# Rework of the within-chunk decay matrices in the SSD part: order of exponential and direction select, and the bias tables behind them

A Trainium2 kernel in Tile, reviewed for correctness before it was run.

## The reference

~~~python
import math
import jax, jax.numpy as jnp
from jax import lax
import numpy as np
D_MODEL = 1024
BATCH = 1
SEQ = 512
DEPTH = 1
CTX_LEN = 256
GRID_W = 64
N_ATTN_HEADS = 16
QK_NOPE_DIM = 64
QK_ROPE_DIM = 32
V_HEAD_DIM = 64
Q_LORA_RANK = 384
KV_LORA_RANK = 256
ROPE_THETA = 10000.0
Q_BLOCK = 128
ATTN_SCALE = (QK_NOPE_DIM + QK_ROPE_DIM) ** -0.5
N_SSD_HEADS = 16
SSD_HEAD_DIM = 64
SSD_GROUPS = 2
HEADS_PER_GROUP = N_SSD_HEADS // SSD_GROUPS
SSD_STATE = 128
SSD_CONV = 5
SSD_CHUNK = 128
D_INNER = N_SSD_HEADS * SSD_HEAD_DIM
GN = SSD_GROUPS * SSD_STATE
XBC_WIDTH = D_INNER + 2 * GN
ATTN_WIDTH = N_ATTN_HEADS * V_HEAD_DIM
MIX_WIDTH = ATTN_WIDTH + D_INNER
D_FF = 2816
FFN_CONV = 3
N_MOD = 6
EPS = 1e-6
IN_SPLITS = (Q_LORA_RANK, KV_LORA_RANK, QK_ROPE_DIM, D_INNER, XBC_WIDTH, 2 * N_SSD_HEADS)
IN_WIDTH = sum(IN_SPLITS)
IN_OFFSETS = tuple(int(o) for o in np.cumsum(IN_SPLITS)[:-1])
kernel_name = "hybrid_mla_ssd_diffusion_layer"
def rms_norm(x, w):
    xf = x.astype(jnp.float32)
    y = xf * lax.rsqrt(jnp.mean(xf * xf, axis=-1, keepdims=True) + EPS)
    return (y * w.astype(jnp.float32)).astype(x.dtype)
def modulate(h, shift, scale):
    return h * (1 + scale) + shift
def in_split(h):
    return jnp.split(h, IN_OFFSETS, axis=-1)
def depthwise_conv(x, w, b):
    k = w.shape[0]
    out = lax.conv_general_dilated(
        x, w[:, None, :].astype(x.dtype), window_strides=(1,), padding=((k // 2, k // 2),),
        dimension_numbers=("NWC", "WIO", "NWC"), feature_group_count=x.shape[-1])
    return out + b
def axial_rope_tables(seq_len):
    n_rows = seq_len // GRID_W
    row = jnp.repeat(jnp.arange(n_rows), GRID_W).astype(jnp.float32)
    col = jnp.tile(jnp.arange(GRID_W), n_rows).astype(jnp.float32)
    axis_dim = QK_ROPE_DIM // 2
    inv_freq = ROPE_THETA ** (-jnp.arange(0, axis_dim, 2, dtype=jnp.float32) / axis_dim)
    ang_r = row[:, None] * inv_freq
    ang_c = col[:, None] * inv_freq
    ang = jnp.concatenate([ang_r, ang_r, ang_c, ang_c], axis=-1)
    return jnp.cos(ang), jnp.sin(ang)
def rotate_half_axial(x):
    def rh(t):
        a, b = jnp.split(t, 2, axis=-1)
        return jnp.concatenate([-b, a], axis=-1)
    xr, xc = jnp.split(x, 2, axis=-1)
    return jnp.concatenate([rh(xr), rh(xc)], axis=-1)
def apply_rope(x, cos, sin):
    xf = x.astype(jnp.float32)
    return (xf * cos + rotate_half_axial(xf) * sin).astype(x.dtype)
def mla_queries(cq, q_norm_w, w_q_up):
    b, l, _ = cq.shape
    q = (rms_norm(cq, q_norm_w) @ w_q_up).reshape(b, l, N_ATTN_HEADS, QK_NOPE_DIM + QK_ROPE_DIM)
    return q[..., :QK_NOPE_DIM], q[..., QK_NOPE_DIM:]
def mla_keys_values(ckv, kv_norm_w, w_kv_up):
    b, l, _ = ckv.shape
    kv = (rms_norm(ckv, kv_norm_w) @ w_kv_up).reshape(b, l, N_ATTN_HEADS, QK_NOPE_DIM + V_HEAD_DIM)
    return kv[..., :QK_NOPE_DIM], kv[..., QK_NOPE_DIM:]
def attend(q_nope, q_rope, k_nope, k_rope, v):
    s = (jnp.einsum("bqhd,bkhd->bhqk", q_nope, k_nope)
         + jnp.einsum("bqhr,bkr->bhqk", q_rope, k_rope)) * ATTN_SCALE
    p = jax.nn.softmax(s.astype(jnp.float32), axis=-1).astype(v.dtype)
    return jnp.einsum("bhqk,bkhd->bqhd", p, v)
def latent_attention(q_nope, q_rope, k_nope, k_rope, v):
    b, s, h, _ = q_nope.shape
    nb = s // Q_BLOCK
    def to_blocks(t):
        return jnp.moveaxis(t.reshape(b, nb, Q_BLOCK, *t.shape[2:]), 1, 0)
    out = lax.map(lambda qb: attend(qb[0], qb[1], k_nope, k_rope, v),
                  (to_blocks(q_nope), to_blocks(q_rope)))
    return jnp.moveaxis(out, 0, 1).reshape(b, s, h * V_HEAD_DIM)
def ssd_prepare(xbc, dt_raw, conv_w, conv_b, dt_bias):
    b, l, _ = xbc.shape
    xbc = jax.nn.silu(depthwise_conv(xbc, conv_w, conv_b))
    xs, bm, cm = jnp.split(xbc, [D_INNER, D_INNER + GN], axis=-1)
    xs = xs.reshape(b, l, SSD_GROUPS, HEADS_PER_GROUP, SSD_HEAD_DIM)
    bm = bm.reshape(b, l, SSD_GROUPS, SSD_STATE)
    cm = cm.reshape(b, l, SSD_GROUPS, SSD_STATE)
    dt = jax.nn.softplus(dt_raw.astype(jnp.float32).reshape(b, l, 2, SSD_GROUPS, HEADS_PER_GROUP)
                         + dt_bias.astype(jnp.float32).reshape(2, SSD_GROUPS, HEADS_PER_GROUP))
    return xs, bm, cm, dt
def segment_decay(cum):
    n = cum.shape[-1]
    diff = cum[..., :, None] - cum[..., None, :]
    mask = jnp.tril(jnp.ones((n, n), dtype=bool))
    return jnp.exp(jnp.where(mask, diff, -jnp.inf))
def ssd_states(xh, dt, A, bm, cm, init_state):
    b, l, g, e, p = xh.shape
    nc = l // SSD_CHUNK
    xd = (xh * dt[..., None]).reshape(b, nc, SSD_CHUNK, g, e, p)
    a_cum = jnp.cumsum(jnp.moveaxis((dt * A).reshape(b, nc, SSD_CHUNK, g, e), 2, -1), axis=-1)
    bc = bm.reshape(b, nc, SSD_CHUNK, g, -1)
    cc = cm.reshape(b, nc, SSD_CHUNK, g, -1)
    decay_to_end = jnp.exp(a_cum[..., -1:] - a_cum)
    chunk_states = jnp.einsum("bclgn,bcgel,bclgep->bcgepn", bc, decay_to_end, xd)
    states = jnp.concatenate([init_state[:, None], chunk_states], axis=1)
    chunk_cum = jnp.cumsum(jnp.pad(a_cum[..., -1], ((0, 0), (1, 0), (0, 0), (0, 0))), axis=1)
    decay_chunks = segment_decay(jnp.moveaxis(chunk_cum, 1, -1))
    states = jnp.einsum("bgezc,bcgepn->bzgepn", decay_chunks, states)
    return (xd, a_cum, bc, cc), states[:, :-1], states[:, -1]
def ssd_output(pieces, entering_states):
    xd, a_cum, bc, cc = pieces
    within = segment_decay(a_cum)
    cb = jnp.einsum("bclgn,bcsgn->bcgls", cc, bc)
    y_diag = jnp.einsum("bcgls,bcgels,bcsgep->bclgep", cb, within, xd)
    y_off = jnp.einsum("bclgn,bcgepn,bcgel->bclgep", cc, entering_states, jnp.exp(a_cum))
    b, nc, q, g, e, p = y_diag.shape
    return (y_diag + y_off).reshape(b, nc * q, g, e, p)
def ssd_finish(y, xs, z, d_skip, norm_w):
    b, l = y.shape[:2]
    y = y + d_skip.reshape(SSD_GROUPS, HEADS_PER_GROUP, 1) * xs
    y = y.reshape(b, l, D_INNER).astype(z.dtype)
    return rms_norm(y * jax.nn.silu(z), norm_w)
def conv_glu(h, w_up, conv_w, conv_b, w_down):
    gate, val = jnp.split(h @ w_up, 2, axis=-1)
    gate = depthwise_conv(gate, conv_w, conv_b)
    return (jax.nn.gelu(gate, approximate=False) * val) @ w_down
def setup_inputs(seed: int = 0) -> dict:
    key = jax.random.key(seed)
    ks = jax.random.split(key, 32)
    f32 = jnp.float32
    L = DEPTH
    def dense(k, shape, fan_in):
        return jax.random.normal(k, shape, f32) * fan_in ** -0.5
    def gain(k, shape):
        return 1.0 + 0.1 * jax.random.normal(k, shape, f32)
    def bias(k, shape):
        return 0.02 * jax.random.normal(k, shape, f32)
    dt0 = jnp.exp(jax.random.uniform(ks[15], (L, 2, N_SSD_HEADS), f32, math.log(1e-3), math.log(1e-1)))
    return {
        "x": jax.random.normal(ks[0], (BATCH, SEQ, D_MODEL), f32),
        "c": jax.random.normal(ks[1], (BATCH, D_MODEL), f32),
        "ctx": jax.random.normal(ks[2], (BATCH, CTX_LEN, D_MODEL), f32),
        "c_ctx": jax.random.normal(ks[3], (D_MODEL,), f32),
        "w_mod": dense(ks[4], (L, D_MODEL, N_MOD * D_MODEL), D_MODEL),
        "b_mod": bias(ks[5], (L, N_MOD * D_MODEL)),
        "mix_pre_norm": gain(ks[6], (L, D_MODEL)),
        "mix_post_norm": gain(ks[7], (L, D_MODEL)),
        "w_in": dense(ks[8], (L, D_MODEL, IN_WIDTH), D_MODEL),
        "q_norm": gain(ks[9], (L, Q_LORA_RANK)),
        "w_q_up": dense(ks[10], (L, Q_LORA_RANK, N_ATTN_HEADS * (QK_NOPE_DIM + QK_ROPE_DIM)), Q_LORA_RANK),
        "kv_norm": gain(ks[11], (L, KV_LORA_RANK)),
        "w_kv_up": dense(ks[12], (L, KV_LORA_RANK, N_ATTN_HEADS * (QK_NOPE_DIM + V_HEAD_DIM)), KV_LORA_RANK),
        "ssd_conv_w": dense(ks[13], (L, SSD_CONV, XBC_WIDTH), SSD_CONV),
        "ssd_conv_b": bias(ks[14], (L, XBC_WIDTH)),
        "ssd_a_log": jnp.log(jax.random.uniform(ks[16], (L, 2, N_SSD_HEADS), f32, 1.0, 16.0)),
        "ssd_dt_bias": dt0 + jnp.log(-jnp.expm1(-dt0)),
        "ssd_d": gain(ks[17], (L, N_SSD_HEADS)),
        "ssd_norm": gain(ks[18], (L, D_INNER)),
        "w_out": dense(ks[19], (L, MIX_WIDTH, D_MODEL), MIX_WIDTH),
        "ffn_pre_norm": gain(ks[20], (L, D_MODEL)),
        "ffn_post_norm": gain(ks[21], (L, D_MODEL)),
        "w_up": dense(ks[22], (L, D_MODEL, 2 * D_FF), D_MODEL),
        "ffn_conv_w": dense(ks[23], (L, FFN_CONV, D_FF), FFN_CONV),
        "ffn_conv_b": bias(ks[24], (L, D_FF)),
        "w_down": dense(ks[25], (L, D_FF, D_MODEL), D_FF),
    }
def reference(x, c, ctx, c_ctx, w_mod, b_mod, mix_pre_norm, mix_post_norm, w_in, q_norm, w_q_up,
              kv_norm, w_kv_up, ssd_conv_w, ssd_conv_b, ssd_a_log, ssd_dt_bias, ssd_d, ssd_norm, w_out,
              ffn_pre_norm, ffn_post_norm, w_up, ffn_conv_w, ffn_conv_b, w_down):
    bsz, seq, _ = x.shape
    cos, sin = axial_rope_tables(seq)
    cos_q, sin_q = cos[:, None, :], sin[:, None, :]
    def flip(t):
        return jnp.flip(t, axis=1)
    for l in range(DEPTH):
        last = l == DEPTH - 1
        mod_x = jnp.split((jax.nn.silu(c) @ w_mod[l] + b_mod[l])[:, None, :], N_MOD, axis=-1)
        mod_c = jnp.split((jax.nn.silu(c_ctx) @ w_mod[l] + b_mod[l])[None, None, :], N_MOD, axis=-1)
        cq_x, ckv_x, kr_x, z_x, xbc_x, dt_x = in_split(
            modulate(rms_norm(x, mix_pre_norm[l]), mod_x[0], mod_x[1]) @ w_in[l])
        cq_c, ckv_c, kr_c, z_c, xbc_c, dt_c = in_split(
            modulate(rms_norm(ctx, mix_pre_norm[l]), mod_c[0], mod_c[1]) @ w_in[l])
        q_nope_x, q_rope_x = mla_queries(cq_x, q_norm[l], w_q_up[l])
        q_rope_x = apply_rope(q_rope_x, cos_q, sin_q)
        k_nope_x, v_x = mla_keys_values(ckv_x, kv_norm[l], w_kv_up[l])
        k_rope_x = apply_rope(kr_x, cos, sin)
        k_nope_c, v_c = mla_keys_values(ckv_c, kv_norm[l], w_kv_up[l])
        attn_x = latent_attention(q_nope_x, q_rope_x,
                                  jnp.concatenate([k_nope_c, k_nope_x], axis=1),
                                  jnp.concatenate([kr_c, k_rope_x], axis=1),
                                  jnp.concatenate([v_c, v_x], axis=1))
        A = -jnp.exp(ssd_a_log[l].astype(jnp.float32)).reshape(2, SSD_GROUPS, HEADS_PER_GROUP)
        xs_x, b_x, c_x, dtv_x = ssd_prepare(xbc_x, dt_x, ssd_conv_w[l], ssd_conv_b[l], ssd_dt_bias[l])
        xs_c, b_c, c_c, dtv_c = ssd_prepare(xbc_c, dt_c, ssd_conv_w[l], ssd_conv_b[l], ssd_dt_bias[l])
        zero_state = jnp.zeros((bsz, SSD_GROUPS, HEADS_PER_GROUP, SSD_HEAD_DIM, SSD_STATE), xs_x.dtype)
        st_cf = ssd_states(xs_c, dtv_c[:, :, 0], A[0], b_c, c_c, zero_state)
        st_cb = ssd_states(flip(xs_c), flip(dtv_c[:, :, 1]), A[1], flip(b_c), flip(c_c), zero_state)
        st_xf = ssd_states(xs_x, dtv_x[:, :, 0], A[0], b_x, c_x, st_cf[2])
        st_xb = ssd_states(flip(xs_x), flip(dtv_x[:, :, 1]), A[1], flip(b_x), flip(c_x), st_cb[2])
        y_x = ssd_output(st_xf[0], st_xf[1]) + flip(ssd_output(st_xb[0], st_xb[1]))
        ssd_x = ssd_finish(y_x, xs_x, z_x, ssd_d[l], ssd_norm[l])
        mix_x = jnp.concatenate([attn_x, ssd_x], axis=-1) @ w_out[l]
        x = x + mod_x[2] * rms_norm(mix_x, mix_post_norm[l])
        if not last:
            q_nope_c, q_rope_c = mla_queries(cq_c, q_norm[l], w_q_up[l])
            attn_c = attend(q_nope_c, q_rope_c, k_nope_c, kr_c, v_c).reshape(bsz, -1, ATTN_WIDTH)
            y_c = ssd_output(st_cf[0], st_cf[1]) + flip(ssd_output(st_cb[0], st_cb[1]))
            ssd_c = ssd_finish(y_c, xs_c, z_c, ssd_d[l], ssd_norm[l])
            mix_c = jnp.concatenate([attn_c, ssd_c], axis=-1) @ w_out[l]
            ctx = ctx + mod_c[2] * rms_norm(mix_c, mix_post_norm[l])
            ffn_c = conv_glu(modulate(rms_norm(ctx, ffn_pre_norm[l]), mod_c[3], mod_c[4]),
                             w_up[l], ffn_conv_w[l], ffn_conv_b[l], w_down[l])
            ctx = ctx + mod_c[5] * rms_norm(ffn_c, ffn_post_norm[l])
        ffn_x = conv_glu(modulate(rms_norm(x, ffn_pre_norm[l]), mod_x[3], mod_x[4]),
                         w_up[l], ffn_conv_w[l], ffn_conv_b[l], w_down[l])
        x = x + mod_x[5] * rms_norm(ffn_x, ffn_post_norm[l])
    return x
_drawn_inputs = setup_inputs
def setup_inputs(seed=0):
    import zlib
    import numpy as np
    out = dict(_drawn_inputs(seed))
    spreads = {}
    factors = {'q_norm': 8.0,
     'kv_norm': 2.895,
     'ssd_conv_b': 14.63,
     'ssd_d': 27.823,
     'ffn_conv_b': 8.0,
     'ssd_norm': 2.955}
    for name, (base, spread) in spreads.items():
        noise = np.random.default_rng([zlib.crc32(name.encode()), seed]).standard_normal(out[name].shape)
        drawn = base * np.exp(spread * noise) if base else spread * noise
        out[name] = __import__('jax').numpy.asarray(drawn.astype(out[name].dtype))
    for name, factor in factors.items():
        out[name] = (out[name] * factor).astype(out[name].dtype)
    return out
~~~

## The kernel before

This version passed the check below.

Parts that the change does not touch are left out, as marked.

~~~python
import collections
import heapq
import math
from contextlib import ExitStack
import numpy as np
import concourse.bass as bass
import concourse.tile as tile
from concourse import mybir
F32 = mybir.dt.float32
F32R = mybir.dt.float32r
AF = mybir.ActivationFunctionType
ALU = mybir.AluOpType
AX = mybir.AxisListType
PSUM = bass.MemoryType.PSUM
P = 128
D = 1024
S = 512
CT = 256
T = S + CT
KD = D // P
NH = 16
NPAIR = NH // 2
NKT = T // P
NX = S // P
DFF = 2816
NF = DFF // P
EPS = 1e-6
SCALE = (64 + 32) ** -0.5
GRID_W = 64
PRM = {}
# ... lines 31 to 36 left out
NPRM = _o
CST = {}
# ... lines 39 to 42 left out
NCST = _o
def constants():
# ... lines 45 to 62 left out
    put("cos", np.tile(np.cos(ang).T, (8, 1)))
    put("sin", np.where(i[:, None] < 64, -1, 1) * np.tile(np.sin(ang).T, (8, 1)))
    put("sel", np.tile(np.eye(32), (2, 1)))
    return c
UNITS, EDGE, MARGIN = 212, 168, 2500
STEP = {1: 1, 2: 2, 3: 4, 4: 4}
ON_PE = 2, 4, 6
BLOCKS = 0, 2, 1, 4, 3, 6, 5, 7
IDLE = 22, 26, 22
WIDE = 64
PACE = 1.25
class Memory:
    def __init__(self, pool, plan=None):
        self.pool, self.plan, self.pieces, self.blocks = pool, plan, [], {}
    def get(self, at, shape, dt=F32):
        n = int(np.prod(shape[1:]))
        i = len(self.pieces)
        if self.plan is None:
            v = self.pool.tile([P, n], dt, name=f"piece{i}", tag=f"piece{i}", bufs=1)[: shape[0], :]
        else:
            (b, o), new = divmod(self.plan[i][0], 4), self.plan[i][1]
            if new:
                self.blocks[b] = self.pool.tile([P, 1024], dt, name=f"block{b}_{i}", tag=f"block{b}", bufs=1)
# ... lines 86 to 91 left out
class Banks:
    def __init__(self, pool):
        self.all = pool.tile([P, 4096], F32, name="banks", tag="banks", bufs=1)
# ... lines 95 to 109 left out
ENGINES = ("PE", "DVE", "Activation", "Pool", "SP")
WAITS = {("Activation", "Activation"): 75, ("Activation", "DVE"): 142, ("Activation", "PE"): 271, ("Activation", "Pool"): 170,
# ... lines 112 to 114 left out
AHEAD = 40000
DMA_START, DMA_WAIT, DMA_AHEAD, DMA_ALONE, RUN, FLYING, DMA_FULL, DMA_FILLS = 650, 910, 3000, 0.8, 80, 8, 600, 40000
def engine_of(x):
    return str(x.engine).split(".")[-1]
TABLE, TICK, WARM, BEGIN = 1340, 10240 / 3, 3060, 570
# ... lines 120 to 160 left out
def table(x):
    return {AF.Tanh: 0, AF.Exp: 0, AF.Ln: 1, AF.Gelu: 2}.get(getattr(x, "func", None))
def rows_used(x):
    if engine_of(x) != "PE":
# ... lines 165 to 390 left out
def build(nc, tc, ctx, a, out, dbg=None, places=None):
    mm = nc.tensor.matmul
    act = nc.scalar.activation
    V, G = nc.vector, nc.gpsimd
    cp = ctx.enter_context(tc.tile_pool(name="cp", bufs=1))
    sl = Memory(ctx.enter_context(tc.tile_pool(name="sl", bufs=1)), places)
    bk = Banks(ctx.enter_context(tc.tile_pool(name="pp", bufs=1, space=PSUM)))
# ... lines 398 to 400 left out
    def c_(shape, name, dt=F32):
        return cp.tile(list(shape), dt, name=name, tag=name, bufs=1)
# ... lines 403 to 412 left out
    def split(hi, lo, src, lo_eng=None):
        act(hi, src, AF.Copy)
        (lo_eng or V).tensor_tensor(out=lo, in0=src, in1=hi, op=ALU.subtract)
    def weight(src, width=1024, lo_eng=None):
        tw = t2 if width <= 512 else t4
# ... lines 418 to 520 left out
    def modulated(k, xt, rB, pr, md, aa, hi, lo):
# ... lines 522 to 527 left out
        for h in pieces:
            V.scalar_tensor_tensor(out=xt[:, h], in0=xt[:, h], scalar=a_, in1=(rB if k else pr)[:, h], op0=ALU.mult, op1=ALU.mult)
            act(hi[:, h], xt[:, h], AF.Identity, bias=b_)
        if not k:
            pfree(pr)
        V.scalar_tensor_tensor(out=lo, in0=xt, scalar=b_, in1=hi, op0=ALU.add, op1=ALU.subtract)
    warm, pw = t2(dt=F32R), pget("s")
    G.memset(warm[:, :256].bitcast(F32), 0.0)
# ... lines 536 to 562 left out
    gate = nc.dram_tensor("gate_rows", (2, NX, P, 512), F32, kind="Internal").ap()
# ... lines 564 to 611 left out
    pfree(*zb)
    ctt = [t4(P, 4, CT) for _ in range(2)]
    for i in range(2):
        load(ctt[i], a["ct"][:, 4 * i : 4 * i + 4, :])
    rC, pr, *_ = token_scale([ctt[i // 2][:, i % 2 * 2 : i % 2 * 2 + 2, :] for i in range(4)], CT, {0: V}, "a")
    hcp = [t4(P, 2, 2, CT, dt=F32R) for _ in range(4)]
    for k in range(KD):
        if k not in ON_PE:
            moddot(kept[k][1], csc, modc[:, 8 + k : 9 + k])
            moddot(kept[k][0], csc, modc[:, k : k + 1])
        modulated(k, ctt[k // 4][:, k % 4, :], rC, pr, modc, scx, hcp[k // 2][:, k % 2, 0, :], hcp[k // 2][:, k % 2, 1, :])
    bk.cut(a=[two(0), two(2)], b=[bank(4), bank(5)], s=[bank(6), bank(7)], m=[])
    def gemm_T(wf, nk, cols, parts=((0, 0), (0, 1), (1, 0))):
        for k in range(nk):
            for pt in parts:
                for po, xf in cols:
                    mm(po, lhsT=wf(k, pt[0]), rhs=xf(k, pt[1]), start=(k == 0 and pt == parts[0]),
                       stop=(k == nk - 1 and pt == parts[-1]))
    hxv = lambda k, p_: hx[k][:, p_, :]
    hcv = lambda k, p_: hcp[k // 2][:, k % 2, p_, :]
    both = lambda pm: ((pm[:, :S], hxv), (pm[:, S:T], hcv))
    blk = lambda w: (lambda k, p_: w[p_][:, k * P : (k + 1) * P])
    load(cst[:, P + 32 :], a["cst"][:, P + 32 : 2 * P + 32])
    for name, w, get in (("trif", 256, t2), ("cos", 1024, t4)):
        tables.append((CST[name][0], get(P, w)))
        load(tables[-1][1], a["cst"][:, tables[-1][0] : tables[-1][0] + w])
    cwh, cbh = c_([P, 60], "cwh"), c_([P, 12], "cbh")
    V.tensor_scalar(out=cwh, in0=R("cw", 0, 60), scalar1=0.5, scalar2=None, op0=ALU.mult)
    V.tensor_scalar(out=cbh, in0=R("cb", 0, 12), scalar1=0.5, scalar2=None, op0=ALU.mult)
    xs, bn, bct = [None] * 2, [None] * 2, [None] * 2
    def xbc(m):
        w = weight(a["wxbc"][m])
        g = (m % 8) // 4 if m < 8 else m % 2
        pm = pget("a")
        gemm_T(blk(w), KD, both(pm) if m < 10 else ((pm[:, :S], hxv),))
        st = t4(P, T)
        for o, n in ((0, S), (S, CT))[: 2 if m < 10 else 1]:
            act(st[:, o : o + n], pm[:, o : o + n], AF.Identity, scale=cwh[:, m * 5 + 2 : m * 5 + 3], bias=cbh[:, m : m + 1])
            for j in (0, 1, 3, 4):
                d = j - 2
                lo, hi = o + max(0, -d), o + n - max(0, d)
                V.scalar_tensor_tensor(out=st[:, lo:hi], in0=pm[:, lo + d : hi + d], scalar=cwh[:, m * 5 + j : m * 5 + j + 1],
                                       in1=st[:, lo:hi], op0=ALU.mult, op1=ALU.add)
        pfree(pm)
        th = t4(P, T)
        n = T if m < 10 else S
        act(th[:, :n], st[:, :n], AF.Tanh)
        if m >= 10:
            bct[g] = t4(P, 2, S)
            V.scalar_tensor_tensor(out=bct[g][:, 1, :], in0=th[:, :S], scalar=1.0, in1=st[:, :S], op0=ALU.add, op1=ALU.mult)
            return
        V.scalar_tensor_tensor(out=st, in0=th, scalar=1.0, in1=st, op0=ALU.add, op1=ALU.mult)
        tx, tc_ = pget("b"), pget("b")
        for c in range(NKT):
            o = (c if c < NX else c - NX) * P
            nc.tensor.transpose((tx if c < NX else tc_)[:, o : o + P], st[:, c * P : (c + 1) * P], ident)
        if m < 8:
            if m % 4 == 0:
                xs[g] = [t4(P, 2, 512) for _ in range(3)]
            o = (m % 4) * P
            for i in range(3):
                src = tx[:, i * 256 : i * 256 + 256] if i < 2 else tc_[:, :256]
                act(xs[g][i][:, :, o : o + P], src.rearrange("p (c n) -> p c n", c=2), AF.Copy)
        else:
            bn[g] = t4(P, NKT, P, dt=F32R), t4(P, NKT, P, dt=F32R)
            act(bct[g][:, 0, :], st[:, :S], AF.Copy)
            for src, o, n in ((tx, 0, NX), (tc_[:, :CT], NX, 2)):
                split(bn[g][0][:, o : o + n], bn[g][1][:, o : o + n], src.rearrange("p (c n) -> p c n", c=n))
        pfree(tx, tc_)
    def latent(wn, nm, width, nrm, extra):
        rawt = []
        for m in range(nm):
            w = weight(a[wn][m])
            pm = pget("a")
            gemm_T(blk(w), KD, both(pm) if width == T else ((pm[:, :S], hxv),))
            rawt.append(t4(P, T) if width == T else t2())
            act(rawt[m], pm[:, :width], AF.Copy)
            pfree(pm)
            yield 8 if width == T else 5
        n_, nt = nm * P, width // P
        ssum = None
        for m in range(nm):
            sq = t4(P, T) if width == T else t2()
            act(sq, rawt[m], AF.Square)
            if ssum is None:
                ssum = sq
            else:
                G.tensor_tensor(out=ssum, in0=ssum, in1=sq, op=ALU.add)
        pS = pget("b")
        for i in range(nt):
            mm(pS[:, i : i + 1], lhsT=ssum[:, i * P : (i + 1) * P], rhs=ones[:, :1], start=True, stop=True)
        ss = small(f"ss{nt}", nt)
        V.tensor_scalar(out=ss, in0=pS[:, :nt], scalar1=n_ * EPS, scalar2=None, op0=ALU.add)
        pfree(pS)
        rb = pget("a")
        rows_of(rb, rsqrt(ss, nt), nt)
        yield 1
        g = c_([P, nm], "lg" + wn)
        V.tensor_scalar(out=g, in0=R(nrm, 0, nm), scalar1=math.sqrt(n_) * extra, scalar2=None, op0=ALU.mult)
        for m in range(nm):
            V.scalar_tensor_tensor(out=rawt[m], in0=rawt[m], scalar=g[:, m : m + 1], in1=rb[:, :width], op0=ALU.mult,
                                   op1=ALU.mult)
        pfree(rb)
        for m in range(nm):
            tx_ = t4(P, 2, S, dt=F32R)
            split(tx_[:, 0, :], tx_[:, 1, :], rawt[m][:, :S])
            (kvx if width == T else cq).append(tx_)
            if width == T:
                if m == 0:
                    kvc.append(t4(P, 2, 2, CT, dt=F32R))
                split(kvc[0][:, m, 0, :], kvc[0][:, m, 1, :], rawt[m][:, S:])
        yield 1
    kvx, kvc, cq = [], [], []
    for m in (10, 11):
        xbc(m)
    run(latent("wcq", 3, S, "qn", SCALE))
    hd_ = c_([P, 80], "hd")
    load(hd_, a["hd"].to_broadcast([P, 80]))
    dsk, dtb, alog = hd_[:, :16], hd_[:, 16:48], hd_[:, 48:]
    raw = t2()
    load(raw, a["wkd"])
    wkd = t4(P, KD, 2, 64, dt=F32R)
    split(wkd[:, :, 0, :], wkd[:, :, 1, :], raw.rearrange("p (k m) -> p k m", k=KD))
    pm = pget("a")
    gemm_T(lambda k, p_: wkd[:, k, :, :].rearrange("p s m -> p (s m)"), KD, both(pm), parts=((0, 0), (0, 1)))
    kdl, kd = t4(64, T), t4(64, T)
    act(kdl, pm[64:128, :T], AF.Copy)
    V.tensor_tensor(out=kd, in0=pm[:64, :T], in1=kdl, op=ALU.add)
    pfree(pm)
    for m in (8, 0, 1, 2, 3):
        xbc(m)
    xsc = lambda g, c: xs[g][c // 2][:, c % 2, :]
    pr = pget("b")
    mm(pr[:64, :S], lhsT=C("rot")[:64, :64], rhs=kd[:, :S], start=True, stop=True)
    kc, ks = t2(64, S), t2(64, S)
    V.tensor_tensor(out=kc[32:64], in0=kd[32:64, :S], in1=C("cos")[32:64], op=ALU.mult)
    V.tensor_tensor(out=ks[32:64], in0=pr[32:64, :S], in1=C("sin")[32:64], op=ALU.mult)
    pfree(pr)
    V.tensor_tensor(out=kd[32:64, :S], in0=kc[32:64], in1=ks[32:64], op=ALU.add)
    krx, krc = t4(96, 2, S, dt=F32R), t2(96, 2, CT, dt=F32R)
    for t in (krx, krc):
        G.memset(t[64:96].bitcast(F32), 0.0)
    split(krx[32:64, 0, :], krx[32:64, 1, :], kd[32:64, :S])
    split(krc[32:64, 0, :], krc[32:64, 1, :], kd[32:64, S:])
    tp = pget("b")
    for c in range(NKT):
        nc.tensor.transpose(tp[:, c * 32 : (c + 1) * 32], kd[:32, c * P : (c + 1) * P], ident[:32, :32])
    chunked = lambda t, o, n: t[:, o : o + n * 32].rearrange("p (c h) -> p c h", h=32)
    every = lambda t, n=32: t[:, :n].unsqueeze(1).to_broadcast([P, NKT, n])
    soft = t4(P, 960)
    sv, se, su, sl_, sm = (chunked(soft, 192 * n, NKT) for n in range(5))
    V.tensor_tensor(out=sv, in0=tp[:, :192].rearrange("p (c h) -> p c h", h=32), in1=every(dtb), op=ALU.add)
    pfree(tp)
    V.scalar_tensor_tensor(out=se, in0=sv, scalar=-1.0, in1=sv, op0=ALU.mult, op1=ALU.max)
    act(se, se, AF.Exp, scale=-1.0)
    V.tensor_scalar(out=su, in0=se, scalar1=1.0, scalar2=None, op0=ALU.add)
    act(sl_, su, AF.Ln)
    V.tensor_scalar(out=su, in0=su, scalar1=-1.0, scalar2=None, op0=ALU.add)
    V.tensor_scalar(out=sm, in0=su, scalar1=0.0, scalar2=None, op0=ALU.is_equal)
    V.tensor_tensor(out=sl_, in0=sl_, in1=sm, op=ALU.add)
    V.tensor_tensor(out=su, in0=su, in1=sm, op=ALU.add)
    V.reciprocal(out=su, in_=su)
    V.tensor_tensor(out=sl_, in0=sl_, in1=su, op=ALU.mult)
    V.tensor_tensor(out=sl_, in0=sl_, in1=se, op=ALU.mult)
    V.scalar_tensor_tensor(out=sl_, in0=sv, scalar=0.0, in1=sl_, op0=ALU.max, op1=ALU.add)
    V.tensor_scalar(out=sl_, in0=sl_, scalar1=1e-37, scalar2=None, op0=ALU.max)
    ssd5, ssd3 = t4(P, 960), t2()
    aF, aB, lnd, cum, nb = (chunked(ssd5, 192 * n, NKT) for n in range(5))
    sw, Dt, E = chunked(ssd3, 0, NKT), chunked(ssd3, 192, NKT), chunked(ssd3, 384, NX)
    G.memset(aF, 0.0)
    G.memset(aB, 0.0)
    act(alog, alog, AF.Exp)
    for t, o in ((aF, 0), (aB, 16)):
        V.scalar_tensor_tensor(out=t[:, :, o : o + 16], in0=sl_[:, :, o : o + 16], scalar=-1.0,
                               in1=every(alog[:, o:], 16), op0=ALU.mult, op1=ALU.mult)
    act(lnd, sl_, AF.Ln)
    fl = lambda t: t.rearrange("p c h -> p (c h)")
    pc, pt_ = pget("s"), pget("s")
    mm(pc[:, :192], lhsT=C("trif"), rhs=fl(aF), start=True, stop=False)
    mm(pc[:, :192], lhsT=C("trib"), rhs=fl(aB), start=False, stop=True)
    mm(pt_[:, :192], lhsT=ones, rhs=fl(aF), start=True, stop=False)
    mm(pt_[:, :192], lhsT=ones, rhs=fl(aB), start=False, stop=True)
    V.tensor_copy(fl(cum), pc[:, :192])
    V.tensor_tensor(out=nb, in0=lnd, in1=cum, op=ALU.subtract)
    V.tensor_tensor(out=fl(sw), in0=pt_[:, :192], in1=fl(nb), op=ALU.add)
    act(fl(sw), fl(sw), AF.Exp)
    act(fl(Dt), pt_[:, :192], AF.Exp)
    act(fl(E), fl(cum[:, :NX, :]), AF.Exp)
    pfree(pc, pt_)
    cbias = t2()
    nbd, skip = (cbias[:, o : o + 64].rearrange("p (c h) -> p c h", h=16) for o in (0, 64))
    dtb_ = sl_
    V.tensor_tensor(out=nbd, in0=nb[:, :NX, :16], in1=nb[:, :NX, 16:], op=ALU.subtract)
    chl = t2(P, S, dt=F32R)
    G.memset(chl[64:].bitcast(F32), 0.0)
    pq = pget("s")
    for c in range(NX):
        mm(pq[:32, c * P : (c + 1) * P], lhsT=aF[:, c, :], rhs=C("trif"), start=True, stop=False)
        mm(pq[:32, c * P : (c + 1) * P], lhsT=aB[:, c, :], rhs=C("trib"), start=False, stop=True)
    act(chl[:32], pq[:32], AF.Copy)
    V.tensor_tensor(out=chl[32:64], in0=pq[:32], in1=chl[:32], op=ALU.subtract)
    pfree(pq)
    dump("cum", fl(cum))
    def rest_of_in():
        for m in (9, 4, 5, 6, 7):
            if m == 6:
                yield from latent("wckv", 2, T, "kvn", 1.0)
            xbc(m)
            yield 8 if m < 10 else 5
    def bc(ap, n):
        return ap.unsqueeze(len(ap.shape)).to_broadcast(list(ap.shape) + [n])
    h8 = lambda ap: ap.rearrange("p (h q) -> p h q", h=8)
    y = []
    sooner = C("trib").bitcast(mybir.dt.int32).unsqueeze(1).to_broadcast([P, 2, P])
    cbd = c_([P, 2 * NX], "cbd")
    ysq = c_([P, 2 * NX], "ysq")
    def ssd(g):
        hd = lambda t, c, dir_: t[:, c, dir_ * 16 + g * 8 : dir_ * 16 + g * 8 + 8]
        BT, CTt = bct[g][:, 0, :], bct[g][:, 1, :]
        gs = slice(g * 512, g * 512 + 512)
        cp_ = t4(P, 2, S, dt=F32R)
        split(cp_[:, 0, :], cp_[:, 1, :], CTt)
        cbt, dg = t2(), t2()
        pcb = pget("s")
        for c in range(NX):
            mm(pcb[:, c * P : (c + 1) * P], lhsT=BT[:, c * P : (c + 1) * P], rhs=CTt[:, c * P : (c + 1) * P],
               start=True, stop=True)
        act(cbt, pcb, AF.Copy)
        pfree(pcb)
        G.tensor_tensor(out=dg.rearrange("p (c n) -> p c n", c=NX), in0=cbt.rearrange("p (c n) -> p c n", c=NX),
                        in1=ident.unsqueeze(1).to_broadcast([P, NX, P]), op=ALU.mult)
        V.reduce_sum(cbd[:, g * NX : g * NX + NX], dg.rearrange("p (c n) -> p c n", c=NX), axis=AX.X)
        for c in range(NX):
            V.scalar_tensor_tensor(out=skip[:, c, g * 8 : g * 8 + 8], in0=dtb_[:, c, g * 8 : g * 8 + 8],
                                   scalar=cbd[:, g * NX + c : g * NX + c + 1], in1=dsk[:, g * 8 : g * 8 + 8], op0=ALU.mult,
                                   op1=ALU.add)
        yield 1
        entering = [[None] * NX for _ in range(2)]
        steps = {0: [4, 5, 0, 1, 2, 3], 1: [5, 4, 3, 2, 1, 0]}
        state = [None, None]
        for n in range(6):
            for dir_ in range(2):
                c = steps[dir_][n]
                if n >= 2:
                    entering[dir_][c] = state[dir_]
                if n == 5:
                    continue
                new, xw = t2(), t2()
                G.tensor_tensor(out=h8(xw), in0=h8(xsc(g, c)), in1=bc(hd(sw, c, dir_), 64), op=ALU.mult)
                xwp = t2(P, 512, dt=F32R), t2(P, 512, dt=F32R)
                split(*xwp, xw, V)
                pS = pget("s")
                for part, (i, j) in enumerate(((0, 0), (1, 0), (0, 1))):
                    mm(pS, lhsT=bn[g][i][:, c, :], rhs=xwp[j], start=part == 0, stop=part == 2)
                if n == 0:
                    act(new, pS, AF.Copy)
                else:
                    G.tensor_tensor(out=h8(new), in0=h8(state[dir_]), in1=bc(hd(Dt, c, dir_), 64), op=ALU.mult)
                    V.tensor_tensor(out=new, in0=pS, in1=new, op=ALU.add)
                pfree(pS)
                state[dir_] = new
                yield 2.5
        for cp2 in range(2):
            M = [t4(P, 4, 256) for _ in range(2)]
            for e in range(8):
                h = g * 8 + e
                pdf = pget("s")
                for dir_ in range(2):
                    mm(pdf[:, dir_ * 256 : dir_ * 256 + 256],
                       lhsT=sel[:, dir_ * 16 + h : dir_ * 16 + h + 1].to_broadcast([P, P]),
                       rhs=chl[:, cp2 * 256 : cp2 * 256 + 256], start=True, stop=True)
                df, at = t2(P, 2, P), slice(cp2 * 256, cp2 * 256 + 256)
                for j in range(2):
                    V.tensor_scalar(out=df[:, j, :], in0=pdf[:, j * P : (j + 1) * P], scalar1=nbd[:, cp2 * 2 + j, h : h + 1],
                                    scalar2=None, op0=ALU.add)
                V.copy_predicated(df, sooner, pdf[:, 256:].rearrange("p (c n) -> p c n", c=2))
                pfree(pdf)
                for j in range(2):
                    act(df[:, j, :], df[:, j, :], AF.Exp, bias=nb[:, cp2 * 2 + j, 16 + h : 17 + h])
                G.tensor_tensor(out=M[e // 4][:, e % 4, :], in0=df.rearrange("p c n -> p (c n)"), in1=cbt[:, at], op=ALU.mult)
                yield 1.5
            for j in range(2):
                c = cp2 * 2 + j
                ya = t2()
                G.tensor_tensor(out=h8(ya), in0=h8(xsc(g, c)), in1=bc(skip[:, c, g * 8 : g * 8 + 8], 64), op=ALU.mult)
                for dir_ in range(2):
                    pO = pget("s")
                    ep = t2(P, 512, dt=F32R), t2(P, 512, dt=F32R)
                    split(*ep, entering[dir_][c], V)
                    for part, (i, j_) in enumerate(((0, 0), (1, 0), (0, 1))):
                        mm(pO, lhsT=cp_[:, i, c * P : (c + 1) * P], rhs=ep[j_], start=part == 0, stop=part == 2)
                    to = t2()
                    V.tensor_tensor(out=h8(to), in0=h8(pO), in1=bc(hd(E, c, dir_), 64), op=ALU.mult)
                    pfree(pO)
                    G.tensor_tensor(out=ya, in0=ya, in1=to, op=ALU.add)
                yield 3
                yd = pget("s")
                for e in range(8):
                    mm(yd[:, e * 64 : e * 64 + 64], lhsT=M[e // 4][:, e % 4, j * P : (j + 1) * P],
                       rhs=xsc(g, c)[:, e * 64 : e * 64 + 64], start=True, stop=True)
                V.tensor_tensor(out=ya, in0=yd, in1=ya, op=ALU.add)
                pfree(yd)
                if not g:
                    y.append(t4())
                zl = t2()
                load(zl, gate[g, c])
                G.tensor_tensor(out=y[c][:, gs], in0=zl, in1=ya, op=ALU.mult)
                act(ya, y[c][:, gs], AF.Square, accum_out=ysq[:, g * NX + c : g * NX + c + 1])
                yield 2.5
    yT = []
    def ssd_finish():
        for c in range(NX):
            V.scalar_tensor_tensor(out=ysq[:, c : c + 1], in0=ysq[:, c : c + 1], scalar=4 * D * EPS,
                                   in1=ysq[:, NX + c : NX + c + 1], op0=ALU.add, op1=ALU.add)
            r = rsqrt(ysq[:, c : c + 1], 1)
            V.tensor_scalar(out=r, in0=r, scalar1=math.sqrt(D), scalar2=None, op0=ALU.mult)
            if c % 2:
                act(y[c], y[c], AF.Copy, scale=r)
            else:
                V.tensor_scalar(out=y[c], in0=y[c], scalar1=r, scalar2=None, op0=ALU.mult)
            yield 2
        for k in range(KD):
            tp = pget("s")
            for c in range(NX):
                nc.tensor.transpose(tp[:, c * P : (c + 1) * P], y[c][:, k * P : (k + 1) * P], ident)
            if k % 2 == 0:
                yT.append(t4(P, 2, S))
            act(yT[k // 2][:, k % 2, :], tp, AF.Copy, scale=R("ssdn", k))
            pfree(tp)
            yield 1
        for k in range(KD):
            dump(f"yT{k}", yT[k // 2][:, k % 2, :])
    kvt = lambda k, p_, i: kvx[k][:, p_, i * P : (i + 1) * P] if i < NX else kvc[0][:, k, p_, (i - NX) * P : (i - NX + 1) * P]
    cqv = lambda k, p_: cq[k][:, p_, :]
    attn = []
    r32 = lambda ap: ap.bitcast(F32)
    vN, rope, ready = {}, {}, {}
    def project(hp):
        if hp % 4 == 0:
            vN[hp // 4] = vn = [t4(P, 2, 512) for _ in range(3)]
            wv = [weight(a["wv"][hp // 4, k], 512, G) for k in range(2)]
            for i in range(NKT):
                pm = pget("p")
                for k in range(2):
                    for xp, wp in ((0, 0), (0, 1), (1, 0)):
                        mm(pm, lhsT=kvt(k, xp, i), rhs=wv[k][wp], start=(k == 0 and wp == 0 and xp == 0),
                           stop=(k == 1 and xp == 1))
                act(vn[i // 2][:, i % 2, :], pm, AF.Copy)
                pfree(pm)
                yield 1.3
        if hp % 2 == 0:
            wr_ = weight(a["wqr"][hp // 2], 384, G)
            pq = pget("p")
            gemm_T(blk(wr_), 3, ((pq, cqv),))
            qr, qsn = t2(), t2()
            act(qr, pq, AF.Copy)
            for to, of in ((slice(0, 64), slice(64, 128)), (slice(64, 128), slice(0, 64))):
                V.tensor_tensor(out=qsn[to], in0=pq[of], in1=C("sin")[to], op=ALU.mult)
            pfree(pq)
            G.tensor_tensor(out=qr, in0=qr, in1=C("cos"), op=ALU.mult)
            G.tensor_tensor(out=qr, in0=qr, in1=qsn, op=ALU.add)
            rope[hp // 2] = qrs = t4(P, 2, S, dt=F32R)
            split(qrs[:, 0, :], qrs[:, 1, :], qr)
            yield 3
        qrs = rope[hp // 2]
        wq = weight(a["wqn"][hp], 384, G)
        qt = [t4(P, 2, S, dt=F32R) for _ in range(2)]
        kx = [t4(P, 2, S, dt=F32R) for _ in range(2)]
        kcj = [t2(P, 2, CT, dt=F32R) for _ in range(2)]
        pq = pget("p")
        gemm_T(blk(wq), 3, ((pq, cqv),))
        split(qt[0][:, 0, :], qt[0][:, 1, :], pq)
        pfree(pq)
        wk = weight(a["wk"][hp], 256, G)
        yield 2
        pk = pget("p")
        gemm_T(blk(wk), 2, ((pk, lambda k, p_: kvx[k][:, p_, :]),))
        split(kx[0][:, 0, :], kx[0][:, 1, :], pk)
        pfree(pk)
        pk = pget("p")
        gemm_T(blk(wk), 2, ((pk[:, :CT], lambda k, p_: kvc[0][:, k, p_, :]),))
        split(kcj[0][:, 0, :], kcj[0][:, 1, :], pk[:, :CT])
        pfree(pk)
        for t_ in (qt, kx, kcj):
            nc.sync.dma_start(out=r32(t_[1][:64]), in_=r32(t_[0][64:128]))
        for j in range(2):
            r0 = ((hp % 2) * 2 + j) * 16
            for o in range(2):
                nc.sync.dma_start(out=r32(qt[j][64 + 16 * o : 80 + 16 * o]), in_=r32(qrs[64 * o + r0 : 64 * o + r0 + 16]))
            nc.sync.dma_start(out=r32(qt[j][96:128]), in_=r32(krx[64:96]))
            nc.sync.dma_start(out=r32(kx[j][64:128]), in_=r32(krx[32:96]))
            nc.sync.dma_start(out=r32(kcj[j][64:128]), in_=r32(krc[32:96]))
        vsx, vsc = t4(P, NX, 4, 64, dt=F32R), t2(P, 2, 4, 64, dt=F32R)
        for i in range(3):
            dst = vsx[:, 2 * i : 2 * i + 2] if i < 2 else vsc
            vin = vN[hp // 4][i][:, :, (hp % 4) * P : (hp % 4 + 1) * P].rearrange("p c (s d) -> p c s d", s=2)
            act(dst[:, :, 0:4:3, :], vin, AF.Copy)
            G.tensor_tensor(out=dst[:, :, 1:3, :], in0=vin, in1=dst[:, :, 0:4:3, :], op=ALU.subtract)
        ready[hp] = list(zip(qt, kx, kcj)), (vsx, vsc)
        yield 2.5
    def scores(qkk, qi, sum_):
        q_, kx_, kc_ = qkk
        sc = pget("sc")
        ox, oc = (0, S) if bk.held[id(sc)][2][0] % 512 == 0 else (CT, 0)
        for part, (x_, y_) in enumerate(((0, 0), (0, 1), (1, 0))):
            for o, n, kk in ((ox, S, kx_), (oc, CT, kc_)):
                mm(sc[:, o : o + n], lhsT=q_[:, x_, qi * P : (qi + 1) * P], rhs=kk[:, y_, :], start=part == 0, stop=part == 2)
        nm = small("nm")
        V.reduce_max(nm, sc[:, :T], axis=AX.X, negate=True)
        pe = t4(P, T)
        act(pe, sc[:, :T], AF.Exp, bias=nm, scale=1.0, accum_out=sum_)
        pfree(sc)
        return pe, ox, oc
    def transposed(pe, ox, oc, pT, q2):
        pTh, pTl, pTc = pT
        qs_ = slice(q2 * P, (q2 + 1) * P)
        tx, tc_ = pget("t"), pget("t")
        for c in range(NKT):
            o = (c if c < NX else c - NX) * P
            s_ = (ox if c < NX else oc) + o
            nc.tensor.transpose((tx if c < NX else tc_)[:, o : o + P], pe[:, s_ : s_ + P], ident)
        tv, tw = tx.rearrange("p (c q) -> p c q", c=NX), tc_[:, :CT].rearrange("p (c q) -> p c q", c=2)
        split(pTh[:, :, qs_], pTl[:, :, qs_], tv)
        split(pTc[:, 0, :, qs_], pTc[:, 1, :, qs_], tw)
        pfree(tx, tc_)
    def weighted(po, pT, vs, j, half):
        vst = lambda c: (vs[0][:, c] if c < NX else vs[1][:, c - NX])[:, 2 * j : 2 * j + 2, :].rearrange("p s d -> p (s d)")
        for part in range(2):
            for c in range(NKT):
                rhs = pT[part][:, c, :] if c < NX else pT[2][:, part, c - NX, :]
                mm(po[:, half * 256 : half * 256 + 256], lhsT=vst(c), rhs=rhs, start=(part == 0 and c == 0),
                   stop=(part == 1 and c == NKT - 1))
    def turned(w):
        V.transpose(out=w[:, 1, :], in_=w[:, 0, :])
        return [w[b * 32 : b * 32 + 8, 1, :] for b in range(4)]
    def pair_of_heads(hp, ahead):
        if hp not in ready:
            yield from project(hp)
        heads, vs = ready.pop(hp)
        if hp % 2 == 0:
            attn.append(t4(P, 2, S))
        at = attn[hp // 2][:, hp % 2, :]
        sums, inv = t2(P, 2, 32), t2()
        G.memset(sums[:, 0, 2 * NX :], 0.0)
        back = nc.dram_tensor(f"sums_{hp}", (2 * NX, P), F32, kind="Internal").ap()
        for j in range(2):
            if j == 1 and ahead:
                yield from project(hp + 1)
            po = pget("o")
            for half in range(2):
                pT = tuple(t4(P, NX, 256, dt=F32R) for _ in range(2)) + (t4(P, 2, 2, 256, dt=F32R),)
                for q2 in range(2):
                    transposed(*scores(heads[j], half * 2 + q2, sums[:, 0, j * NX + half * 2 + q2 :][:, :1]), pT, q2)
                    yield 1.9
                weighted(po, pT, vs, j, half)
                yield 1.4
            lo_, hi_ = (slice(64, 128), slice(0, 64)) if j == 0 else (slice(0, 64), slice(64, 128))
            ol = t2()
            act(ol[hi_], po[lo_], AF.Copy)
            V.tensor_tensor(out=at[hi_], in0=po[hi_], in1=ol[hi_], op=ALU.add)
            pfree(po)
        V.reciprocal(out=sums[:, 0, : 2 * NX], in_=sums[:, 0, : 2 * NX])
        for b, piece in enumerate(turned(sums)):
            nc.sync.dma_start(out=back[:, b * 32 : b * 32 + 32], in_=piece)
        for j in range(2):
            nc.sync.dma_start(out=inv[j * 64 : j * 64 + 64],
                              in_=back[j * NX : j * NX + NX].rearrange("(o n) p -> o (n p)", o=1).to_broadcast([64, S]))
        G.tensor_tensor(out=at, in0=at, in1=inv, op=ALU.mult)
    def group_sums():
# ... lines 1081 to 1100 left out
    held = nc.dram_tensor("held_rows", (NX, P, D), F32, kind="Internal").ap()
    scratch = nc.dram_tensor("mod_rows", (4, 8, P), F32, kind="Internal").ap()
# ... lines 1103 to 1203 left out
    def transposes(i, hn):
# ... lines 1205 to 1207 left out
        for k in range(KD):
            hi, lo, b = h2[k][:, 0, i * P : (i + 1) * P], h2[k][:, 1, i * P : (i + 1) * P], mod[:, 24 + k : 25 + k]
            act(hi, tp[:, k * P : (k + 1) * P], AF.Identity, bias=b)
            V.scalar_tensor_tensor(out=lo, in0=tp[:, k * P : (k + 1) * P], scalar=b, in1=hi, op0=ALU.add, op1=ALU.subtract)
        pfree(tp)
    tails = []
# ... lines 1214 to 1225 left out
    EARLY = 3
# ... lines 1227 to 1230 left out
    def gated(j, gate, other, used):
        cv = t2()
        act(cv, gate, AF.Identity, scale=R("fw", j * 3 + 1), bias=R("fb", j))
        V.scalar_tensor_tensor(out=cv[:, 1:], in0=gate[:, : S - 1], scalar=R("fw", j * 3), in1=cv[:, 1:], op0=ALU.mult,
                               op1=ALU.add)
# ... lines 1236 to 1241 left out
        if j % 2:
            ga, gb = gT[-2:]
            m = t4(P, 4, 256)
            G.tensor_tensor(out=m[:, 0], in0=ga[:, late], in1=gb[:, late], op=ALU.add)
            G.tensor_tensor(out=m[:, 1], in0=m[:, 0], in1=ga[:, early], op=ALU.subtract)
            G.tensor_tensor(out=m[:, 2], in0=ga[:, early], in1=ga[:, late], op=ALU.subtract)
            G.tensor_tensor(out=m[:, 3], in0=gb[:, early], in1=m[:, 1], op=ALU.subtract)
            mixed.append([m[:, i] for i in range(4)])
    upw = lambda j: [weight(a["wup"][2 * j + s_]) for s_ in range(2)]
# ... lines 1251 to 1290 left out
    PAIRS = range(NF // 2)
# ... lines 1292 to 1306 left out
    def right_of(name, q):
# ... lines 1308 to 1313 left out
        else:
            t = y = right[q]
        V.tensor_tensor(out=t, in0=x, in1=y, op=ALU.subtract)
        return t
    def sweep(po, lname, rname, first=False, done=None):
# ... lines 1319 to 1353 left out
    X, W, Y, Z = ([pget("a") for _ in range(2)] for _ in range(4))
# ... lines 1355 to 1379 left out
def lay_out(inputs):
# ... lines 1381 to 1417 left out
    return {
# ... lines 1419 to 1421 left out
        "wmod": wmod,
        "prm": prm, "cst": constants(), "hd": c(np.concatenate([g[n].reshape(1, -1) for n in ("ssd_d", "ssd_dt_bias", "ssd_a_log")], 1)),
        "wz": c(z.reshape(KD, P, D)), "wxbc": mt(xbc), "wckv": mt(ckv), "wcq": mt(cq),
        "wkd": mt(np.concatenate([dt, kr[:, turn]], 1), 64)[0],
# ... lines 1426 to 1431 left out
def trace(arrays, planned=None, dbg_shapes=None, **kw):
    import concourse.bacc as bacc
    nc = bacc.Bacc("TRN2", target_bir_lowering=False, num_devices=1, dynamic_dma_scratch_size=4096)
    a = {n: nc.dram_tensor(f"in_{n}_dram", v.shape, F32, kind="ExternalInput").ap() for n, v in arrays.items()}
    out = nc.dram_tensor("out_0_dram", (S, D), F32, kind="ExternalOutput").ap()
    dbg = {n: nc.dram_tensor(f"dbg_{n}", s, F32, kind="ExternalOutput").ap() for n, s in (dbg_shapes or {}).items()}
    with tile.TileContext(nc, schedule_with_timeline_sim=True, **kw) as tc, ExitStack() as ctx:
# ... lines 1439 to 1446 left out
        for order in planned[2].values():
            for i, j in zip(order, order[1:]):
                tc.add_manual_dep(real[j], real[i].name, follows, reason="planned order")
# ... lines 1450 to 1463 left out
~~~

## The change

For every head and pair of chunks the kernel builds a decay matrix that takes the forward recurrence on one side of the diagonal and the backward recurrence on the other. The new version exponentiates each direction on ScalarE straight from the PSUM rows with its own per-partition bias from `nb`, the backward half in place in PSUM. One `copy_predicated` then merges the two finished halves. This removes two VectorE adds per head and the `nbd` difference table, and so moves work from VectorE to ScalarE.

~~~diff
--- before.py
+++ after.py
@@ -798,11 +798,10 @@
     act(fl(Dt), pt_[:, :192], AF.Exp)
     act(fl(E), fl(cum[:, :NX, :]), AF.Exp)
     pfree(pc, pt_)
     cbias = t2()
-    nbd, skip = (cbias[:, o : o + 64].rearrange("p (c h) -> p c h", h=16) for o in (0, 64))
+    skip = cbias[:, :64].rearrange("p (c h) -> p c h", h=16)
     dtb_ = sl_
-    V.tensor_tensor(out=nbd, in0=nb[:, :NX, :16], in1=nb[:, :NX, 16:], op=ALU.subtract)
     chl = t2(P, S, dt=F32R)
     G.memset(chl[64:].bitcast(F32), 0.0)
     pq = pget("s")
     for c in range(NX):
@@ -880,15 +879,14 @@
                     mm(pdf[:, dir_ * 256 : dir_ * 256 + 256],
                        lhsT=sel[:, dir_ * 16 + h : dir_ * 16 + h + 1].to_broadcast([P, P]),
                        rhs=chl[:, cp2 * 256 : cp2 * 256 + 256], start=True, stop=True)
                 df, at = t2(P, 2, P), slice(cp2 * 256, cp2 * 256 + 256)
-                for j in range(2):
-                    V.tensor_scalar(out=df[:, j, :], in0=pdf[:, j * P : (j + 1) * P], scalar1=nbd[:, cp2 * 2 + j, h : h + 1],
-                                    scalar2=None, op0=ALU.add)
+                for dir_ in range(2):
+                    for j in range(2):
+                        v = pdf[:, dir_ * 256 + j * P : dir_ * 256 + (j + 1) * P]
+                        act(v if dir_ else df[:, j, :], v, AF.Exp, bias=hd(nb, cp2 * 2 + j, dir_)[:, e : e + 1])
                 V.copy_predicated(df, sooner, pdf[:, 256:].rearrange("p (c n) -> p c n", c=2))
                 pfree(pdf)
-                for j in range(2):
-                    act(df[:, j, :], df[:, j, :], AF.Exp, bias=nb[:, cp2 * 2 + j, 16 + h : 17 + h])
                 G.tensor_tensor(out=M[e // 4][:, e % 4, :], in0=df.rearrange("p c n -> p (c n)"), in1=cbt[:, at], op=ALU.mult)
                 yield 1.5
             for j in range(2):
                 c = cp2 * 2 + j
~~~

## The check

The check is the build for the chip, then a run in the instruction-level simulator with its race detector on. The run must end, and the outputs must be finite and agree with the reference within bounds. The ways it can end:

A. it passes
B. a data race: two accesses to the same memory (SBUF, PSUM or DRAM) that nothing orders, a PSUM bank conflict among them
C. a semaphore race: a wait that different increments can meet, or an increment or clear that is not ordered with a wait and can change what the wait sees
D. deadlock or hang: instructions wait on each other for ever, whether the build finds the cycle, the simulator stops, or the run times out
E. NaN or inf turns up in an output or on the way
F. wrong values: finite, but they differ from the reference by more than the check allows
G. a read of memory that was never written or still holds another tile's data, or an access out of bounds
H. the build refuses the kernel: no space, an operand or instruction that the hardware rules do not allow, or a check of the builder such as low-precision accumulation
I. the chip stops the program with an error

## The review, before the run

**Algebra and indices.** `pdf[s, dir_*256 + j*128 + l]` holds the running sum `cum[l]` of one head and direction, broadcast over partitions. `nb` is `lnd - cum` at source position s. `hd(nb, cp2 * 2 + j, dir_)[:, e : e + 1]` resolves to column `dir_*16 + g*8 + e`, which is `dir_*16 + h`. That is the column the old bias used for the backward direction, and for the forward one after `nbd` cancels. Each selected entry is still `exp(cum[l] - cum[s] + ln dt[s])`. The diagonal still takes the backward value, and `skip` still adds the forward term.

**Buffers.** `skip` moves from offset 64 to offset 0 of `cbias`, and nothing else uses that tile now that `nbd` is gone. The number and order of `t2`/`t4` requests are unchanged, so indices into `places` do not shift. `df[:, 0, :]` and `df[:, 1, :]` are both fully written by the `dir_ == 0` trips before `copy_predicated` touches them.

**PSUM.** The two matmuls into `pdf` are single start/stop groups on disjoint columns, so nothing accumulates after the second start. The backward exponential reads and writes the same fp32 columns, and ScalarE may write 4-byte data to PSUM. Order is matmul, then ACT, then `V.copy_predicated(df, sooner, pdf[:, 256:]...)`, then `pfree(pdf)`. Tile tracks these as accesses to one tile and serializes accesses to one bank. No manual semaphore is involved. ScalarE writes do not change the written-bits, and the next user of the bank begins with `start=True`.

**Plan and engines.** Each head still issues five elementwise instructions before the GpSimd multiply, now four ACT and one DVE. All use Exp, so no new table set appears. No new wait cycle is visible; the omitted planner lines remain a small residue.

**Numerics, the doubtful place.** The old code selected the exponent first and exponentiated once. Every argument was then a decay (non-positive) plus `ln dt`. The new code runs Exp on the full 128 × 128 square for both directions, including the half that is thrown away.

On the discarded forward half, s > l. There `cum[l] - cum[s]` is the positive sum of `dt * |A|` over the positions between them, up to 127 terms. fp32 exp overflows above about 88.7.

From `setup_inputs`, |A| is uniform in 1 to 16 and `dt0` is log-uniform in 0.001 to 0.1. The token-varying part of `dt_raw` has variance near 1.36, since (1 + scale) adds about 0.36. That multiplies the mean of `dt` by nearly 2.

Overflow therefore needs roughly `dt0 * |A| * exp(mu) * 2 * 127 > 91`, that is `dt0 * |A| * exp(mu) > 0.36`. About one head-direction in six meets this, and there are 32 of them with four chunks each. A head with `dt0 = 0.08` and |A| = 14 reaches about 280. Having no overflow at all has a chance well below one per cent. The backward half has the mirror problem for s < l.

So `act(v if dir_ else df[:, j, :], v, AF.Exp, ...)` writes +inf into `df` and into PSUM. `copy_predicated` is a select and not a multiply by zero, so the infinities should be dropped before the `G.tensor_tensor` with `cbt`. The final output could be finite and right. Nothing clamps the argument, however, and a simulator that requires finite intermediate values stops at the first such ACT. The clamp `scalar1=1e-37` before `Ln` guards only against `ln 0` and does not bound this sum.

**Least trusted place:** the four-way Exp loop, on the entries the mask later discards.

A 0.22, B 0.02, C 0.01, D 0.02, E 0.66, F 0.03, G 0.01, H 0.02, I 0.01

Forecast: E

## The result

The version produced NaN or inf.

~~~text
NonfiniteError: dt.float32@banks_64_set+3456:[[4096, 128], [1, 128]]_acted has 166 nonfinite elements, 1.01318359375%
~~~

## The repair

A later version passed the same check. Against the failing version:

~~~diff
--- before.py
+++ after.py
@@ -793,20 +793,21 @@
     mm(pt_[:, :192], lhsT=ones, rhs=fl(aB), start=False, stop=True)
     V.tensor_copy(fl(cum), pc[:, :192])
     V.tensor_tensor(out=nb, in0=lnd, in1=cum, op=ALU.subtract)
     V.tensor_tensor(out=fl(sw), in0=pt_[:, :192], in1=fl(nb), op=ALU.add)
     act(fl(sw), fl(sw), AF.Exp)
     act(fl(Dt), pt_[:, :192], AF.Exp)
     act(fl(E), fl(cum[:, :NX, :]), AF.Exp)
     pfree(pc, pt_)
     cbias = t2()
-    skip = cbias[:, :64].rearrange("p (c h) -> p c h", h=16)
+    nbd, skip = (cbias[:, o : o + 64].rearrange("p (c h) -> p c h", h=16) for o in (0, 64))
     dtb_ = sl_
+    V.tensor_tensor(out=nbd, in0=nb[:, :NX, :16], in1=nb[:, :NX, 16:], op=ALU.subtract)
     chl = t2(P, S, dt=F32R)
     G.memset(chl[64:].bitcast(F32), 0.0)
     pq = pget("s")
     for c in range(NX):
         mm(pq[:32, c * P : (c + 1) * P], lhsT=aF[:, c, :], rhs=C("trif"), start=True, stop=False)
         mm(pq[:32, c * P : (c + 1) * P], lhsT=aB[:, c, :], rhs=C("trib"), start=False, stop=True)
     act(chl[:32], pq[:32], AF.Copy)
     V.tensor_tensor(out=chl[32:64], in0=pq[:32], in1=chl[:32], op=ALU.subtract)
     pfree(pq)
@@ -874,24 +875,24 @@
             M = [t4(P, 4, 256) for _ in range(2)]
             for e in range(8):
                 h = g * 8 + e
                 pdf = pget("s")
                 for dir_ in range(2):
                     mm(pdf[:, dir_ * 256 : dir_ * 256 + 256],
                        lhsT=sel[:, dir_ * 16 + h : dir_ * 16 + h + 1].to_broadcast([P, P]),
                        rhs=chl[:, cp2 * 256 : cp2 * 256 + 256], start=True, stop=True)
                 df, at = t2(P, 2, P), slice(cp2 * 256, cp2 * 256 + 256)
-                for dir_ in range(2):
-                    for j in range(2):
-                        v = pdf[:, dir_ * 256 + j * P : dir_ * 256 + (j + 1) * P]
-                        act(v if dir_ else df[:, j, :], v, AF.Exp, bias=hd(nb, cp2 * 2 + j, dir_)[:, e : e + 1])
+                for j in range(2):
+                    act(df[:, j, :], pdf[:, j * P : (j + 1) * P], AF.Identity, bias=nbd[:, cp2 * 2 + j, h : h + 1])
                 V.copy_predicated(df, sooner, pdf[:, 256:].rearrange("p (c n) -> p c n", c=2))
                 pfree(pdf)
+                for j in range(2):
+                    act(df[:, j, :], df[:, j, :], AF.Exp, bias=nb[:, cp2 * 2 + j, 16 + h : 17 + h])
                 G.tensor_tensor(out=M[e // 4][:, e % 4, :], in0=df.rearrange("p c n -> p (c n)"), in1=cbt[:, at], op=ALU.mult)
                 yield 1.5
             for j in range(2):
                 c = cp2 * 2 + j
                 ya = t2()
                 G.tensor_tensor(out=h8(ya), in0=h8(xsc(g, c)), in1=bc(skip[:, c, g * 8 : g * 8 + 8], 64), op=ALU.mult)
                 for dir_ in range(2):
                     pO = pget("s")
                     ep = t2(P, 512, dt=F32R), t2(P, 512, dt=F32R)
~~~

## Which parts matter

Each of these was run through the same check:

- only the part of the repair at lines 802 to 804 (from `skip = cbias[:, :64].rearrange("p (c h) -> p c h", h=16)`) of the failing version: produced NaN or inf, as before

## Why

**The fault.** The failing version exponentiates before it selects:

`act(v if dir_ else df[:, j, :], v, AF.Exp, bias=hd(nb, cp2 * 2 + j, dir_)[:, e : e + 1])`

This runs Exp over the full 128 × 128 square of source position s (partition) and target position l (column), for both directions. Only afterwards does `V.copy_predicated(df, sooner, ...)` discard one half of each square.

`pdf` holds `cum[l]`, and the bias `nb` is `lnd - cum` at s, so the argument is `cum[l] - cum[s] + ln dt[s]`. On the wanted side, the difference of sums is a decay and, rounding aside, not positive. On the unwanted side it has the opposite sign: a sum of `dt * |A|` over the positions between the two, up to 127 terms. Above about 88.7, fp32 exp is inf. `setup_inputs` draws |A| from 1 to 16 and `dt0` up to 0.1, so an average step a little above 0.7 is enough, and the message shows that at least one head reaches it.

**The message.** It names `banks_64_set+3456:[[4096, 128], [1, 128]]`. The `banks` tile has 4096 columns in 512-column banks, and 3456 = 6 × 512 + 384. The offset 384 inside a bank is `dir_*256 + j*P` with `dir_` = 1 and `j` = 1, taking `pdf` as a whole bank. So the failing operation is the backward exponential written in place in PSUM.

The unwanted backward entries have s < l. The 166 bad elements out of 16384 are the printed 1.013 %. They fit a corner triangle of the largest l − s, since 18 diagonals would hold 171. Their positions are not printed, so that is an inference.

**The repair.** The lines that cure the fault are those in the head loop. Identity with bias `nbd` puts `cum_f[l] + nb_f[s] - nb_b[s]` into `df`. `copy_predicated` overwrites the backward side with the raw `cum_b[l]`. Exp with the backward bias then runs once over each half of the merged tile.

The `nbd` term cancels the wrong bias on the forward side, so every argument reaching that Exp is, rounding aside, a non-positive decay plus `ln dt`. No result exceeds `dt` beyond rounding. The overflow is no longer computed, so this is a cure and not a silenced check.

The restored `nbd` and its `V.tensor_tensor` subtraction are needed because the Identity reads `nbd`, but they do nothing alone. The run with only that part still produced NaN or inf, because the full-square Exp loop stayed.

The return of `skip` to offset 64 of `cbias` only makes room for `nbd`. The use of ScalarE Identity, where the version before used `V.tensor_scalar`, is an engine choice: both add the same bias, and both versions passed.

**Not settled.** The message does not say which group, head or chunk pair failed, nor whether other squares, forward ones included, would also overflow. The final output of the failing version is unknown. Clamping the arguments before the four exponentials might also pass; that was not run.

## On a chip

By the code the harm on a chip is probably none: the infinities lie in entries that `copy_predicated` overwrites in `df` or does not copy from PSUM, and the next matmul group in that bank begins with `start=True`. This rests on reading the code and on `copy_predicated` being a pure select; no chip run is shown, so the checker may be the only party that objects.

## The review in hindsight

The review forecast E and named the mechanism. The deciding step was to compare the order of select and exponential: "The new code runs Exp on the full 128 × 128 square for both directions, including the half that is thrown away." It then fixed the sign on the discarded side and bounded the sum with the ranges in `setup_inputs`.

It also separated the two questions that matter: the select drops the infinities, so the output could be right, yet a checker of intermediate values still stops. It worked the numbers on the forward half and called the backward half "the mirror problem". The message's offset, 384 columns into a bank, points to that backward half. The count of 166 elements is in keeping with the argument.

No real flaw shows. Its estimate of how many heads overflow rests on an assumed spread of `dt_raw`, and the single message neither confirms nor refutes that share.

## What to carry to other kernels

When a change moves a mask or select to after an exponential, work out the argument on the side that will be thrown away. A decay that is safe on one side of the diagonal becomes a growth on the other, and the number of terms times the largest step bounds it, to be compared with about 88 in fp32. A select may keep infinities out of the result, but a check on intermediate values still stops at the exponential that makes them. Select the exponent first and exponentiate once, as the versions that passed do.
